# A change to a kernel

A Trainium2 kernel in raw Bass. Each change is traced through the code before it is run; then its result is given, and at the end why.

## The inputs

From the reference program:

~~~python
D_MODEL = 1024
BATCH = 1
SEQ = 256
DEPTH = 1
CHUNK = 64
N_MIXERS = 3
PLE_DIM = 256
D_FF = 4 * D_MODEL
NORM_EPS = 1e-6
SSM_GROUP = 16
SSM_GROUPS = D_MODEL // SSM_GROUP
SSM_STATE = 64
DT_MIN = 1e-3
DT_MAX = 1e-1
CONV_WIDTH = 3
FOX_HEAD_DIM = 64
FOX_HEADS = D_MODEL // FOX_HEAD_DIM
Q_BLOCK = 128
N_SSM_LAYERS = len(range(0, DEPTH, N_MIXERS))
N_CONV_LAYERS = len(range(1, DEPTH, N_MIXERS))
N_FOX_LAYERS = len(range(2, DEPTH, N_MIXERS))
DEPTH_2 = 2
GRID_W = 64
CTX_LEN = 256
HEAD_DIM = 64
BRANCH_WIDTH = D_MODEL // 2
FOURIER_GROUP_DIM = 64
FOURIER_GROUPS = BRANCH_WIDTH // FOURIER_GROUP_DIM
CONV_WIDTH_2 = BRANCH_WIDTH
CONV_KERNEL = 31
GQA_Q_HEADS = BRANCH_WIDTH // HEAD_DIM
GQA_GROUP = 4
GQA_KV_HEADS = GQA_Q_HEADS // GQA_GROUP
DIFF_QK_DIM = HEAD_DIM
DIFF_V_DIM = 2 * HEAD_DIM
DIFF_HEADS = BRANCH_WIDTH // DIFF_V_DIM
N_BRANCH = 4
FFN_HIDDEN = -(-8 * D_MODEL // (3 * 256)) * 256
ROPE_BASE = 10000.0
AXIS_ROT_DIM = HEAD_DIM // 2
EPS = 1e-6
def setup_inputs(seed=0):
    out = dict(first_inputs(seed))
    for name, value in second_inputs(seed + 1).items():
        if name != "x":
            out[name + "_2"] = value
    return out
def setup_inputs(seed=0):
    import zlib
    import numpy as np
    out = dict(_drawn_inputs(seed))
    spreads = {}
    factors = {'norm_ple': 8.0,
     'ssm_lam_re': 8.0,
     'ssm_lam_im': 2.874,
     'ssm_log_dt': 2.889,
     'ssm_b_re': 3.976,
     'ssm_b_im': 3.963,
     'ssm_c_re': 4.088,
     'ssm_c_im': 3.996,
     'norm_mix_2': 8.0,
     'conv_b_2': 8.0,
     'conv_ln_g_2': 8.0,
     'conv_ln_b_2': 8.0,
     'q_norm_2': 8.0,
     'k_norm_2': 8.0,
     'lam_q1_2': 4.267,
     'lam_k1_2': 3.067,
     'lam_q2_2': 3.862,
     'lam_k2_2': 5.504,
     'diff_norm_2': 8.0,
     'norm_ffn_2': 6.947,
     'final_norm_2': 2.908}
    for name, (base, spread) in spreads.items():
        noise = np.random.default_rng([zlib.crc32(name.encode()), seed]).standard_normal(out[name].shape)
        drawn = base * np.exp(spread * noise) if base else spread * noise
        out[name] = __import__('jax').numpy.asarray(drawn.astype(out[name].dtype))
    for name, factor in factors.items():
        out[name] = (out[name] * factor).astype(out[name].dtype)
    return out
~~~

## The kernel

This version passes the check below. Parts that the changes do not touch are left out, as marked.

~~~python
from contextlib import ExitStack
import numpy as np
import concourse.bass as bass
from concourse import mybir
F32 = mybir.dt.float32
F32R = mybir.dt.float32r
I32 = mybir.dt.int32
ALU = mybir.AluOpType
ACT = mybir.ActivationFunctionType
AX_X = mybir.AxisListType.X
P = 128
D = 1024
KD = D // P
SEQ = 256
CTX = 256
# ... lines 16 to 18 left out
GROUPS, GH, STATE = 64, 16, 64
CH = 8
NCH = SEQ // CH
PAIRS = GROUPS // 2
LAYERS = 2
BW = 512
TAPS = 31
# ... lines 26 to 71 left out
    def __init__(self, name, n, body, src, kts, cols, units=1):
        self.name, self.n, self.body, self.src, self.units = name, n, body, src, units
        self.kts, self.cols = kts, cols
        self.halves = None
def build(nc, A, out, spill):
    ctx = ExitStack()
    with ctx:
# ... lines 79 to 104 left out
        xh = sb("xh", [P, KD, SEQ + CTX], F32R)
        xl = sb("xl", [P, KD, SEQ + CTX], F32R)
# ... lines 107 to 111 left out
        gb = ctx.enter_context(nc.psum_tensor("gb", [P, 4, 512], F32))
        mb = ctx.enter_context(nc.psum_tensor("mb", [P, 4, 512], F32))
# ... lines 114 to 149 left out
        E = part_d("E", [P, PAIRS, 2, CH, GH])
# ... lines 151 to 160 left out
        gain = at("gain", [P, PAIRS, GH], F32, offset=u_at)[0]
        s_at = part_d.mark[0]
        S = part_d("S", [P, NCH, 2, PAIRS])
# ... lines 164 to 192 left out
        pr2 = part_2("pr2", [P, 2, 1024])
# ... lines 194 to 213 left out
        mix = part_2("mix", [P, KD, SEQ + CTX])
        lamv = at("lamv", [P, 4, 2 * 64], F32, offset=hid_at)[0]
        beside(part_2, 0)
        brh = part_2("brh", [P, 4, SEQ + CTX], F32R)
# ... lines 218 to 230 left out
        dqTh = z3("dqTh", [P, 4, SEQ + CTX], F32R)
        beside(z3, 0)
        dqTl = z3("dqTl", [P, 4, SEQ + CTX], F32R)
# ... lines 234 to 241 left out
        dq = at("dq", [P, 4, BW], F32, offset=x_at)[0]
# ... lines 243 to 311 left out
        s_xh = sem("operand_hi")
        s_xl = sem("operand_lo")
# ... lines 314 to 320 left out
        s_xn = sem("x_normed")
# ... lines 322 to 375 left out
        s_mx = sem("mixed_pair_complete")
        s_mh = sem("mixed_hi")
        s_ml = sem("mixed_lo")
# ... lines 379 to 416 left out
        for l in range(LAYERS):
            win, wf = A["w_in_2"][l], [A[n][l] for n in ("w_four_2", "w_conv_2", "w_gqa_2", "w_diff_2")]
            f1, f3, f2, wo = A["w_ffn1_2"][l], A["w_ffn3_2"][l], A["w_ffn2_2"][l], A["w_out_2"][l]
# ... lines 420 to 468 left out
        GROUPS_ADA = ((0, 14), (14, 24), (24, 36), (36, 40), (40, 44), (44, 48))
# ... lines 470 to 500 left out
        def home(n, T):
            o = HOME.get(n, 0) if T == SEQ else 0
            return slice(o, o + T)
# ... lines 504 to 523 left out
        def layer_T(l):
            return SEQ + CTX if l == 0 else SEQ
        def load(sp, g):
# ... lines 527 to 538 left out
            else:
# ... lines 540 to 545 left out
                sp.dma_start(rawv(g % RING, p.kts[j], p.cols), p.src(it, j)).then_inc(landed[g % RING], 16)
# ... lines 547 to 572 left out
        def ada_copy(act, i):
            act.wait_ge(ada_used, GROUPS_ADA[i][1])
            act.wait_ge(s_at, i)
            nc.scalar.copy(adat[:, :], ada_acc[i]).then_inc(s_ac, 1)
# ... lines 577 to 590 left out
        def _(sp):
# ... lines 592 to 609 left out
            for g in range(2):
                sp.dma_start(gain[64 * g:64 * g + 64, :, :], rowg[g].partition_broadcast(64)).then_inc(s_Bn, 16)
# ... lines 612 to 643 left out
            for g in range(BEFORE_ZEROS, len(RINGSEQ)):
# ... lines 645 to 649 left out
                for l in range(LAYERS):
                    here = x[:, :, 0:layer_T(l)]
                    if g == L2[l]["zf"].g[1]:
                        sp.wait_ge(s_xf, l + 1)
                        sp.dma_start(spill[:, :, 0:layer_T(l)], here).then_inc(s_xs, 16)
                    if g == L2[l]["b", 3].g[6]:
                        sp.wait_ge(s_xs, 16 * (l + 1))
                        sp.wait_ge(s_ott, l + 1)
                        sp.dma_start(here, spill[:, :, 0:layer_T(l)]).then_inc(s_xd, 16)
# ... lines 659 to 670 left out
        def wait_drained(eng, p, it, j, more=0):
# ... lines 672 to 681 left out
        def two(t, slot, T):
            return t[:, slot, 0:2 * T].rearrange("p (b t) -> p b t", b=2)
        def split_hi(act, g, h):
# ... lines 685 to 689 left out
            nc.scalar.copy(split_half(wh, p, j, h), raw_half(p, it, j, h)).then_inc(hi_ready, 1)
# ... lines 691 to 700 left out
        def gemm_act(act, p, evac, before=None, tail=None, split_first=True):
# ... lines 702 to 727 left out
        def pair_tanh(act, p, T, th=th):
# ... lines 729 to 734 left out
        NORMS = [(1, SEQ, True), (1, SEQ, True)]
# ... lines 736 to 742 left out
        def squares_act(act, n, ring):
            T = SEQ if n == 2 else NORMS[n][1]
            act.wait_ge(s_sp, SIX[n])
            if n == 5:
# ... lines 747 to 749 left out
                nc.scalar.activation(ring[:, 1, 0:T], x[:, 7, 0:T], ACT.Square).then_inc(s_sq, 1)
            else:
                act.wait_ge(s_xr, LAST[n])
                nc.scalar.activation(ring[:, 0:2, 0:T], x[:, 6:8, 0:T], ACT.Square).then_inc(s_sq, 1)
        def norm_act(act, n, src, ring, ready=None):
            kt, T, _ = NORMS[n]
            for k in range(kt):
# ... lines 757 to 759 left out
                nc.scalar.activation(ring[:, k % 4, 0:T], src(k), ACT.Square).then_inc(s_sq, 1)
# ... lines 761 to 797 left out
        def norm_pe(pe, n, ring, dg, late=None, blocks=()):
# ... lines 799 to 859 left out
        def rsqrt_beside(T1, ms, y, yp, t, wide=None, last=None):
# ... lines 861 to 866 left out
            for i in range(3):
# ... lines 868 to 870 left out
                if i == 2 and wide is not None:
# ... lines 872 to 874 left out
                step(v.scalar_tensor_tensor(yp if i < 2 else y if last is None else last, t, 1.5, y,
# ... lines 876 to 879 left out
        def rms_head_dve(dve, T1, n, dg, count, eps):
            kt, T, _ = NORMS[n]
# ... lines 882 to 914 left out
        def weigh(T1, ring, f):
            v = nc.vector
            for i in range(2):
                src = ring[:, (2 if f < 2 else 0) + i, 0:SEQ]
                T1.wait()
                if f + i == 0:
                    T1.add(v.tensor_scalar(wsq[:, :], src, gsq[:, 0, 1:2], None, ALU.mult))
                else:
                    T1.add(v.scalar_tensor_tensor(wsq[:, :], src, gsq[:, f + i, 1:2], wsq[:, :],
                                                  ALU.mult, ALU.add))
        def squares(T1, ring, f, nf, ts, more=None):
# ... lines 926 to 929 left out
            a = slice(2 + f % 2, 2 + f % 2 + nf)
            xs = x[:, f:f + nf, ts]
            dst = ring[:, a, ts] if f < 2 else ring[:, f % 2:f % 2 + nf, ts]
            T1.wait()
            T1.add(nc.vector.tensor_tensor(dst, xs, xs, ALU.mult))
            if more is not None:
                more(T1, ring, f)
            if f < 2:
                return
            T1.wait()
            ins = nc.vector.tensor_tensor(ring[:, a, ts], ring[:, a, ts], dst, ALU.add)
            if f + nf == 6:
                ins.then_inc(s_sp, 1)
            else:
# ... lines 944 to 973 stand in the diff
                    ins.then_inc(s_xn, 1)
                if k:
# ... lines 976 to 982 stand in the diff
                            ins = nc.vector.scalar_tensor_tensor(lo, src, shift(k - 1, i), hi,
                                                                 ALU.add, ALU.subtract)
                        if i < len(parts(T)) - 1:
                            T1.add(ins)
                    ins.then_inc(s_xl, 1)
        def vec(col):
# ... lines 989 to 1043 left out
        LAG = 2
# ... lines 1045 to 1093 left out
        def grouped_act(act, l):
            mine = pairs(l)
            def copies(n, e):
# ... lines 1097 to 1100 left out
                nc.scalar.copy(gprobt[:, (2 * g + e) % 4, 0:nk(n)], mb[:, n % 2, 0:nk(n)]).then_inc(s_tc, 1)
            for i in range(len(mine) + LAG + 1):
# ... lines 1103 to 1108 left out
                if i >= LAG + 1:
                    n0 = mine[i - LAG - 1][0]
# ... lines 1111 to 1113 left out
                    nc.scalar.copy(brh[:, h // 2, t * P:t * P + P], mb[:, 2 + g % 2, 0:P]).then_inc(s_gh, 1)
        def grouped_dve(dve, D1, l):
            mine = pairs(l)
            v = nc.vector
            for i in range(len(mine) + LAG + 2):
# ... lines 1119 to 1123 left out
                if i >= LAG + 2:
                    n0 = mine[i - LAG - 2][0]
# ... lines 1126 to 1128 left out
                    v.tensor_tensor(brl[:, h // 2, t * P:t * P + P], mb[:, 2 + g % 2, 0:P],
                                    brh[:, h // 2, t * P:t * P + P].bitcast(F32), ALU.subtract).then_inc(s_gl, 1)
# ... lines 1131 to 1169 left out
        def diff_act(act, l):
            mine = items(l, "d")
            for i in range(len(mine) + 3):
# ... lines 1173 to 1177 left out
                if 2 <= i < len(mine) + 2:
# ... lines 1179 to 1182 left out
                    nc.scalar.copy(probt[:, n % 2, 0:nk(n)], mb[:, n % 2, 0:nk(n)]).then_inc(s_tc, 1)
                if i >= 3:
# ... lines 1185 to 1187 left out
                    nc.scalar.copy(dq[:, t, h * P:h * P + P], mb[:, 2 + n % 2, 0:P]).then_inc(s_on, 1)
# ... lines 1189 to 1212 left out
        def heads_act(act, l, name, nt):
            p = L2[l][name]
            def evac(it, j):
                multiplied(act, p, it, j)
                nc.scalar.copy(gkv[:, 0:nt, j * 256:(j + 1) * 256], tview(p, j, nt)).then_inc(drained[unit(p, j)[0]], 1)
# ... lines 1218 to 1264 left out
        def wide_act(act, l, name, nt, more=None, ahead_of=None):
            p = L2[l][name]
            def evac(t):
                tile_multiplied(act, p, nt, t)
                src, done = tile_view(p, t), t % 2
                if name == "gq":
                    e_i = [a.rearrange("p (i e d) -> p e i d", i=4, e=2) for a in (gq[:, t], mb[:, t], tmpg[:, t % 2])]
                    src = src.rearrange("p (e i d) -> p e i d", i=4, e=2)
# ... lines 1273 to 1279 left out
                elif name == "zf":
                    if t % 2 == 0:
                        nc.scalar.copy(zf[:, t, :], src).then_inc(s_zc, 1)
# ... lines 1283 to 1306 left out
        def X2(n, T):
            return lambda j, k: (xh[:, k, home(n, T)], xl[:, k, home(n, T)])
        def XM(T):
            return lambda j, k: (brh[:, k, home("layer", T)], brl[:, k, home("layer", T)]) if k < 4 else X2("layer", T)(j, k)
        def XB(n, T, hi=brh, lo=brl, place="layer"):
            return lambda j, k: (hi[:, k, home(place, T)], lo[:, k, home(place, T)]) if j % 2 else X2(n, T)(j, k)
# ... lines 1313 to 1316 left out
        def layer_pe(pe, l):
            q, T = L2[l], layer_T(l)
            nt = T // P
            n0 = 2 + 3 * l
            if l:
                norm_pe(pe, n0, sqr2, dg2, blocks=ada_tail["ffn2_01"])
# ... lines 1323 to 1329 left out
            gemm_pe(pe, q["cv"], T, X2(n0, T), first_use(pe, s_xl, op0[n0]), last_modulation, THREE)
            wide_pe(pe, l, "zf", nt)
            def dft_tokens(s_):
                if s_ == 0:
                    pe.wait_ge(s_tab, 16)
                    pe.wait_ge(s_mod, (3, 5)[l])
                else:
                    pe.wait_ge(s_brh, 4 * (BRN[l][0] - nt // 2 + s_))
                    pe.wait_ge(s_brl, 4 * (BRN[l][0] - nt // 2 + s_))
                wait_drained(pe, q["zf"], 0, s_, 1)
                for f in range(4):
                    for g in range(2):
                        for par in range(2):
                            z = zf[:, 2 * s_ + par, f * P + 64 * g:f * P + 64 * g + 64]
# ... lines 1344 to 1349 left out
            def dft_groups(s_):
                pe.wait_ge(s_d1c, 2 * l + s_ + 1)
# ... lines 1352 to 1364 left out
            gemm_pe(pe, q["b", 0], T, XB(n0, T), branch4(pe, l, 0))
            transposes_pe(pe, l, "g", 0, 5)
            grouped_pe(pe, l)
            gemm_pe(pe, q["b", 2], T, XB(n0, T, place=None), branch4(pe, l, 2))
            wide_pe(pe, l, "dq", nt)
            pe.wait_ge(s_cy, l + 1)
            for f in range(4):
                ins = nc.tensor.matmul(mb[:, 1, 0:T], ones[:, :], cy[:, f, 0:T], start=(f == 0), stop=(f == 3))
            ins.then_inc(s_cm, 1)
            wide_pe(pe, l, "dk", 4)
            pe.wait_ge(s_cc, 4 * l + 4)
            norm_sums_pe(pe, n0 + 1, sqr2)
            wide_pe(pe, l, "dv", 4, between=lambda: norm_spread_pe(pe, n0 + 1, dg2))
            pe.wait_ge(s_cz, 4 * l + 4)
# ... lines 1379 to 1386 stand in the diff
            def selected(l, i):
                if l and i == 1:
                    ada_block(pe, ada_tail["out1"][3])
                if i == (1, 3)[l]:
                    ada_select(pe, IN_NORM[q["wo"].name])
            for half in range(2):
                for i in range(1 + half):
                    gemm_pe(pe, q["f1", half, i], T, X2(n0 + 2, T), None if half else first_use(pe, s_xl, op0[n0 + 2]),
                            (lambda i: selected(l, i)) if half == 0 else None,
                            lead=() if half else THREE)
                ffn2_pe(pe, q["f2", half], T, FL[l][half], final_transposes if half and l == LAYERS - 1 else None)
        def final_transposes(it, j):
            p = L2[LAYERS - 1]["f2", 1]
            i = 4 * it + j
            for k in ([i - 1] if i else []) + ([KD - 1] if i == KD - 1 else []):
                wait_drained(nc.tensor, p, k // 4, k % 4, 1)
                for a in range(2):
                    dst = gb[:, 1, a * P:a * P + P] if k == KD - 1 else mb[:, 2 * a + k // 4, (k % 4) * P:(k % 4) * P + P]
                    ins = nc.tensor.transpose(dst, x[:, k, a * P:a * P + P], ident)
                if k in (3, 6, 7):
                    ins.then_inc(s_ot, 1)
        def first_use(pe, sem_, n):
            def need(it, j, k):
# ... lines 1410 to 1420 stand in the diff
                        pe.wait_ge(s_brl, 4 * BRN[l][b])
            return need
        BRN, n_ = [], 0
        for l in range(LAYERS):
            row = {}
            for b in (0, 1, 3):
                n_ += (layer_T(l) // SEQ if b == 0 else 1)
# ... lines 1428 to 1431 left out
        def tlist(l, kind):
            nt = layer_T(l) // P
            if kind == "g":
                return [(gkv, gkTh[:, :], gkTl[:, :], 0, 4, 1.0)] + \
                    [(gq, brh[:, f, :], brl[:, f, :], f * P, nt, 0.125) for f in range(4)]
            both = [((dq, dqTh[:, f, :], dqTl[:, f, :], f * P, nt, 0.125),
                     (dk, brh[:, f, :], brl[:, f, :], f * P, 4, 1.0)) for f in range(4)]
# ... lines 1439 to 1446 left out
        def transposes_pe(pe, l, kind, i0, i1):
            if i0 == 0:
                pe.wait_ge(s_qn, 2 * l + (1 if kind == "g" else 2))
            for i in range(i0, i1):
                src, hi, lo, w, ntk, _ = tlist(l, kind)[i]
# ... lines 1452 to 1454 left out
                for t in range(ntk):
                    ins = nc.tensor.transpose(mb[:, i % 4, t * P:t * P + P], src[:, t, w:w + P], ident)
                ins.then_inc(s_qt, 1)
        def transposes_act(act, l, kind, i0, i1):
            for i in range(i0, i1):
                src, hi, lo, w, ntk, scale = tlist(l, kind)[i]
                act.wait_ge(s_qt, TN[l, kind] + i + 1)
                nc.scalar.activation(hi[:, 0:ntk * P], mb[:, i % 4, 0:ntk * P], ACT.Copy, scale=scale)\
                    .then_inc(s_qtc, 1)
        def transposes_dve(dve, l, kind, i0, i1):
            for i in range(i0, i1):
                src, hi, lo, w, ntk, scale = tlist(l, kind)[i]
                dve.wait_ge(s_qtc, TN[l, kind] + i + 1)
                nc.vector.scalar_tensor_tensor(lo[:, 0:ntk * P], mb[:, i % 4, 0:ntk * P], scale,
                                               hi[:, 0:ntk * P].bitcast(F32), ALU.mult, ALU.subtract)\
                    .then_inc(s_qtl, 1)
        def back_pe(pe, l, o):
            nt = layer_T(l) // P
            pe.wait_ge(s_oh, l + 1)
            for f in range(4):
                for t in range(nt):
                    ins = nc.tensor.transpose(mb[:, f, t * P:t * P + P], o[:, t, f * P:f * P + P], ident)
            ins.then_inc(s_ott, 1)
        def ffn2_pe(pe, p, T, pairs, after=None):
            def turn(it):
                for j in range(p.body):
# ... lines 1481 to 1483 left out
                    for k in range(kt):
# ... lines 1485 to 1490 left out
                        XH, XL = fhh[:, k, home("layer", T)], fhl[:, k, home("layer", T)]
# ... lines 1492 to 1496 left out
                    if after is not None:
                        after(it, j)
            for it in range(p.n // p.body):
                turn(it)
        def layer_act(act, l):
            q, T = L2[l], layer_T(l)
            nt = T // P
            n0 = 2 + 3 * l
            operand_act(act, n0, sqr2, shift_of(l, 0), (lambda: ada_copy(act, 4)) if l else None)
# ... lines 1506 to 1516 left out
            def dft_copy(s_):
                act.wait_ge(s_d1, 2 * l + s_ + 1)
                nc.scalar.copy(dft1[:, :, :].rearrange("p a (m q) -> p a q m", q=2),
                               mb[:, :, :].rearrange("p b (a q m) -> p (b a) q m", a=2, q=2)).then_inc(s_d1c, 1)
            def dft_hi(s_):
                act.wait_ge(s_d2, 2 * l + s_ + 1)
                if s_ == 0 and l:
                    act.wait_ge(mm_done, 2 * q["zf"].m0)
                for f in range(4):
                    nc.scalar.copy(brh[:, f, b0(l) + s_ * SEQ:b0(l) + (s_ + 1) * SEQ], mb[:, f, 0:SEQ]).then_inc(s_brh, 1)
# ... lines 1527 to 1540 left out
            def conv_squares():
                norm_act(act, n0 + 1, lambda k: cy[:, k, 0:T], sqr2,
# ... lines 1543 to 1547 left out
            wide_act(act, l, "dq", nt)
            act.wait_ge(s_cy, l + 1)
            wide_act(act, l, "dk", 4, conv_squares)
            wide_act(act, l, "dv", 4, ahead_of=conv_tanh)
            transposes_act(act, l, "d", 0, 4)
            diff_act(act, l)
            for f in range(4):
                act.wait_ge(s_cs, 4 * l + f + 1)
                nc.scalar.mul(brh[:, f, home("layer", T)], cy[:, f, 0:T], 0.5).then_inc(s_brh, 1)
            gemm_act(act, q["b", 1], pair_tanh(act, q["b", 1], T, th2))
# ... lines 1558 to 1566 stand in the diff
                if (it, j) == (1, 3):
                    mixed_hi(4, 6)
            gemm_act(act, q["b", 3], pair_tanh(act, q["b", 3], T, th2), before)
            mixed_hi(6, KD)
            gemm_act(act, q["wo"], lambda it, j: None, tail=lambda: squares_act(act, n0 + 2, sqr2))
            operand_act(act, n0 + 2, sqr2, shift_of(l, 24), None if l else lambda: ada_copy(act, IN_NORM["out0"]))
            for half in range(2):
# ... lines 1574 to 1579 left out
                else:
                    gemm_act(act, q["f2", half], lambda it, j: None,
                             tail=(lambda: squares_act(act, n0 + 3, sqr2)) if half else None)
            act.wait_ge(s_res, 4 + l)
        def final_view(a, part):
            return (mb[:, 2 * a, :], mb[:, 2 * a + 1, 0:3 * P], gb[:, 1, a * P:a * P + P])[part]
# ... lines 1586 to 1588 left out
        def square_final_part(part):
            nc.scalar.wait_ge(s_ot, part + 1)
            for a in range(2):
                if part + a:
                    nc.scalar.wait_ge(s_oc, 2 * part + a)
                src = final_view(a, part)
                nc.scalar.activation(osq[:, 0:src.shape[1]], src, ACT.Square, accum_out=fsum[:, a, part:part + 1])\
# ... lines 1596 to 1598 left out
        def ffn1_act(act, l, half, i, T):
            p, n0 = L2[l]["f1", half, i], ffn_pair0(l, half, i)
            t0 = 4 * 2 * i if half else 0
            def evac(it, j):
                if l and half == 0 and it == 0 and j == 3:
                    ada_copy(act, IN_NORM["out1"])
                pair = it * 2 + j // 2
                if j % 2 == 0:
                    multiplied(act, p, it, j)
                    nc.scalar.activation(two(th2, (j // 2) % 2, T), gview(p, j, T), ACT.Tanh, scale=0.5)\
                        .then_inc(s_ft, 1)
                else:
                    if half and i == 0 and j == 1 and it == 0:
                        act.wait_ge(mm_done, 2 * (L2[l]["f2", 0].m0 + 8))
                    act.wait_ge(s_fp, it * 2 + (n0 + j // 2 + 1))
                    nc.scalar.mul(fhh[:, slice(it * 4 + t0 + 2 * (j // 2), it * 4 + t0 + 2 * (j // 2) + 2), home("layer", T)], two(pr2, (j // 2) % 2, T), 0.5)\
                        .then_inc(s_fh, 1)
            trips = p.n // p.body
            for it in range(trips):
                for j in range(p.body):
                    nxt = ahead(p, it, j)
                    if nxt is not None:
                        split_hi(act, nxt, 0)
# ... lines 1622 to 1627 stand in the diff
            for f in range(4):
                nc.scalar.activation(dqTh[:, f, home("layer", T)], mb[:, f, 0:T], ACT.Copy, scale=dgain[:, l:l + 1])\
                    .then_inc(s_brh, 1)
        def modulation_part(dve, D1, i):
            n0, n1 = GROUPS_ADA[i]
            l = n0 // ADA
            c0, nb = 2 * (n0 - ADA * l), n1 - n0
            dve.wait_ge(s_at, i + 1)
            src = ada_out[i].rearrange("p (h r) -> p h r", h=2)[:, :, 0:2 * nb].rearrange("p h (b s) -> p h b s", s=2)
            bias = vecs[:, V_BADA + 48 * l + c0:V_BADA + 48 * l + c0 + 2 * nb].rearrange("p (b h) -> p h b", h=2)
            for h in range(2):
                D1.add(nc.vector.tensor_tensor(mod[:, l, c0 + h:c0 + 2 * nb:2, :], src[:, h, :, :],
# ... lines 1640 to 1673 left out
        def layer_dve(dve, D1, l):
            q, T = L2[l], layer_T(l)
            nt, ns = T // P, T // SEQ
            n0 = 2 + 3 * l
# ... lines 1678 to 1683 left out
            norm_dve(dve, D1, n0, gain_of(l, 0), sqr2, dg2, shift=shift_of(l, 0))
# ... lines 1685 to 1691 left out
            else:
                dve.wait_ge(s_xl, op0[n0 + 1])
# ... lines 1694 to 1698 left out
            for pair in range(2):
                j = 2 * pair
                wait_drained(dve, p, 0, j, 1)
                multiplied(dve, p, 0, j + 1)
                for i in range(2):
                    ins = v.scalar_tensor_tensor(upad[:, 2 * pair + i, 0:ns, pad:pad + SEQ],
                                                 two(th2, pair, T)[:, i, :].rearrange("p (s t) -> p s t", s=ns), 1.0,
# ... lines 1706 to 1742 left out
            def rotate(t_, w, tmp2, into=None):
                dve.wait_ge(s_tab, 16)
                nh = w // 64
                for t in range(2):
# ... lines 1747 to 1754 left out
                    o = a if into is None else into[:, t, 0:w].rearrange("p (h e d) -> p h e d", e=2, d=32)
# ... lines 1756 to 1759 left out
            def grouped_heads():
                all_drained(dve, q["gq"])
                here = gq if ns == 2 else mb
                yield from head_norm(here, BW, nt, qkg[:, l, 0, :], tmpg, squared=ns == 1)
                yield from rotate(here, BW, tmpg, into=None if ns == 2 else gq)
            def tap_steps():
                for k in range(TAPS):
                    for f in range(4):
# ... lines 1768 to 1773 left out
                        else:
# ... lines 1775 to 1777 left out
                            src, dst = m if k > FROM_PSUM else a, m if FROM_PSUM <= k < TAPS - 1 else a
                            D1.add(v.scalar_tensor_tensor(dst, u, w, src, ALU.mult, ALU.add))
# ... lines 1780 to 1783 left out
            FROM_PSUM = (TAPS_FIRST + TAPS_ZF + TAPS_EARLY + TAPS_DFT + 3 * TAPS_0) // 4
# ... lines 1785 to 1787 left out
            def dft_lo(s_):
                n = (BRN[l][0] - ns + s_) * 4
                for f in range(4):
                    dve.wait_ge(s_brh, n + f + 1)
                    v.tensor_tensor(brl[:, f, b0(l) + s_ * SEQ:b0(l) + (s_ + 1) * SEQ], mb[:, f, 0:SEQ],
                                    brh[:, f, b0(l) + s_ * SEQ:b0(l) + (s_ + 1) * SEQ].bitcast(F32), ALU.subtract).then_inc(s_brl, 1)
# ... lines 1794 to 1821 left out
            def beside_0(pair):
                if pair == 3:
                    return
                for _ in range(HEAD_STEPS if pair < 2 else 99):
                    if next(heads_of_q, 1):
                        break
                taps(TAPS_0)
                if pair == 2:
                    D1.wait()
                    dve.sem_inc(s_qn, 1)
            def mixed_lo(k0, k1):
# ... lines 1833 to 1839 stand in the diff
                p = q["b", b]
                for it in range(2):
                    for j in range(0, 4, 2):
                        s_, pair = (j // 2) % 2, 2 * it + j // 2
                        wait_drained(dve, p, it, j, 1)
                        if b == 3 and pair == 2:
                            mixed_lo(0, 4)
                        if b == 3 and pair == 3:
# ... lines 1848 to 1859 stand in the diff
                            between(pair)
            branch_dve(0, beside_0)
            transposes_dve(dve, l, "g", 0, 2)
            grouped_dve(dve, D1, l)
            dve.wait_ge(s_gl, pair_index(items(l, "g")[-1]) + 1)
            taps(TAPS_2)
            branch_dve(2, lambda pair: taps(TAPS_2 if pair < 3 else 0))
# ... lines 1867 to 1869 left out
            all_drained(dve, q["dq"])
            rotating = rotate(dq, BW, tmpd)
# ... lines 1872 to 1879 left out
            rms_head_dve(dve, D1, n0 + 1, dg2, BW, LN_EPS)
# ... lines 1881 to 1884 left out
            dve.wait_ge(s_rb, n0 + 2)
# ... lines 1886 to 1900 left out
            for f in range(4):
                dve.wait_ge(s_brh, n + f + 1)
                v.scalar_tensor_tensor(brl[:, f, home("layer", T)], cy[:, f, 0:T], 0.5, brh[:, f, home("layer", T)].bitcast(F32),
                                       ALU.mult, ALU.subtract).then_inc(s_brl, 1)
            def merge_heads():
                for t in range(nt):
                    a = dq[:, t, :].rearrange("p (h d) -> p h d", d=P)
# ... lines 1908 to 1916 left out
                for t in range(nt):
                    a = dq[:, t, :].rearrange("p (h d) -> p h d", d=P)
# ... lines 1919 to 1926 left out
            branch_dve(1, lambda pair: [next(merging, None) for _ in range(3)])
# ... lines 1928 to 1953 left out
            for half in range(2):
                for i in range(1 + half):
                    p, f0 = q["f1", half, i], ffn_pair0(l, half, i)
                    t0 = 4 * 2 * i if half else 0
                    for it in range(p.n // p.body):
                        for j in range(0, p.body, 2):
                            pair, s_ = f0 + 2 * it + j // 2, (j // 2) % 2
                            if half == 0 and it == 1 and j == 0:
                                modulation_part(dve, D1, IN_NORM[q["wo"].name])
                            dve.wait_ge(s_ft, pair + 1)
# ... lines 1964 to 1971 left out
                            dve.wait_ge(s_fh, pair + 1)
                            t = t0 + 4 * it + j
                            v.scalar_tensor_tensor(fhl[:, t:t + 2, home("layer", T)], two(pr2, s_, T), 0.5,
                                                   fhh[:, t:t + 2, home("layer", T)].bitcast(F32),
                                                   ALU.mult, ALU.subtract).then_inc(s_fl, 1)
# ... lines 1977 to 1985 left out
                nc.vector.scalar_tensor_tensor(dqTl[:, f, home("layer", T)], mb[:, f, 0:T], dgain[:, l:l + 1],
                                               dqTh[:, f, home("layer", T)].bitcast(F32), ALU.mult, ALU.subtract)\
                    .then_inc(s_brl, 1)
        @block.scalar
        def _(act):
# ... lines 1991 to 1996 left out
            nc.scalar.copy(sm[:, 0:3, :], mb[:, 1, 0:96].rearrange("p (a q) -> p a q", a=3)).then_inc(s_lc, 1)
# ... lines 1998 to 2024 left out
            nc.scalar.copy(x[:, :, 0:SEQ], gb[:, :, :].rearrange("p b (k t) -> p (b k) t", k=2)).then_inc(s_x1, 1)
            def f_row_zero(r):
# ... lines 2027 to 2029 left out
                for ri in range(2):
                    nc.scalar.copy(Fg[r][:, :, ri, 0, :], Bb[:, ri, 8 * r:8 * r + 8, :]).then_inc(s_F0, 1)
            act.wait_ge(s_fp5, 1)
            nc.scalar.copy(fac[:, :], gb[:, 3, 0:NCH]).then_inc(s_fac, 1)
# ... lines 2034 to 2036 left out
            nc.scalar.copy(Ct[:, 0, :, 0:GH], gb[:, 1, :].rearrange("p (q h) -> p q h", h=GH)).then_inc(s_Ctc, 1)
            nc.scalar.mul(Ct[:, 1, :, 0:GH], gb[:, 2, :].rearrange("p (q h) -> p q h", h=GH), -1.0).then_inc(s_Ctc, 1)
            act.wait_ge(s_vt, 1)
            nc.scalar.copy(vecs[:, :], gb[:, 1, 0:480]).then_inc(s_vc, 1)
# ... lines 2041 to 2069 left out
            for b in range(2):
                nc.scalar.copy(lags[:, b, :, :], mb[:, b, :].rearrange("p (q h) -> p q h", h=GH)).then_inc(s_Kc, 1)
# ... lines 2072 to 2084 left out
            def gelu_hi(d):
                act.wait_ge(s_yg, d + 1)
                nc.scalar.mul(xh[:, d, home("glu", SEQ)], gl[:, d % 2, 3, :], 0.5).then_inc(s_xh, 1)
# ... lines 2088 to 2097 left out
            def relu(it, j):
# ... lines 2099 to 2102 left out
                nc.scalar.copy(hidh[:, slice(it * 8 + 2 * j, it * 8 + 2 * j + 2), :], two(pr, j % 2, SEQ)).then_inc(s_rq, 1)
# ... lines 2104 to 2107 left out
            nc.scalar.copy(pth[:, :, :], gb[:, 3, :].rearrange("p (k t) -> p k t", k=2)).then_inc(s_ph, 1)
# ... lines 2109 to 2131 left out
        def _(pool):
# ... lines 2133 to 2175 left out
            def e_half(r, ri):
                q = slice(8 * r, 8 * r + 8)
# ... lines 2178 to 2181 left out
                dst = E[:, 8 * r:8 * r + 8, ri, :, :]
                P1.add(g_.tensor_tensor(dst, pj[0], lw[ri], ALU.mult))
                pstep(g_.tensor_tensor(tmp, pj[1], lw[1 - ri], ALU.mult))
                pstep(g_.tensor_tensor(dst, dst, tmp, (ALU.add, ALU.subtract)[ri]))
# ... lines 2186 to 2190 left out
            for s_ in range(2):
                o = V_C + 8 * s_
                pstep(g_.tensor_scalar(sc[:, :, 30 + s_], sc[:, :, 30 + s_], 0.5, 0.5, ALU.mult, ALU.add))
                pstep(g_.tensor_tensor(sc[:, :, 30 + s_], sc[:, :, 30 + s_], vecs[:, o:o + 8], ALU.mult))
# ... lines 2195 to 2203 left out
            for p in phases:
                if p is L2[0]["cv"]:
# ... lines 2206 to 2218 left out
                def turn(it, p=p):
                    for j in range(p.body):
                        m = p.m0 + j
                        if p is p_glu and it == 0 and j < EARLY_GLU:
                            continue
                        if p is p_glu and it == 0 and j == EARLY_GLU:
                            pool.wait_ge(w_ready, 2 * EARLY_GLU)
                        if j == 2 and it == 0:
                            for l in range(LAYERS):
                                if p is L2[l]["b", 2]:
                                    grouped_pool(pool, l)
                                if p is L2[l]["b", 1]:
                                    diff_pool(pool, l, P1)
                        for h in range(2):
                            pool.wait_ge(hi_ready, it * (2 * p.body) + (2 * m + h + 1))
                            nc.gpsimd.tensor_tensor(split_half(wl, p, j, h), raw_half(p, it, j, h),
                                                    split_half(wh, p, j, h).bitcast(F32), ALU.subtract)\
                                .then_inc(w_ready, 1)
                for it in range(p.n // p.body):
# ... lines 2238 to 2244 stand in the diff
                return nc.tensor.matmul(o, L[:, k, :], XH, start=False, stop=sp_)
            def leading():
                for j in sorted(set(j for j, b in lead)):
                    wait_drained(pe, p, 0, j)
                if T > 256 and p.name in AFTER_NORM:
                    pe.wait_ge(s_ac, IN_NORM[AFTER_NORM[p.name]] + 1)
                pe.wait_ge(w_ready, 2 * (p.m0 + lead[-1][0]) + lead[-1][1] + 1)
                kt = p.kts[0]
                for k in range(kt):
                    need(0, 0, k)
                    XH, XL = X(0, k)
                    for j, b in lead:
                        ins = products(gview(p, j, T)[:, b, :], split_half(wh, p, j, b), split_half(wl, p, j, b), k,
                                       XH, XL, k == 0 and (b == 0 or T > 256),
                                       k == kt - 1 and ((j, 1 - b) not in lead or b == 1 or T > 256))
                        if k == kt - 1:
                            ins.then_inc(mm_done, 1)
            def turn(it):
                for j in range(p.body):
# ... lines 2264 to 2266 left out
                    if it == 0 and j == 0 and lead:
                        leading()
                    if kb == 0 and (it or (j, 0) not in lead):
                        wait_drained(pe, p, it, j)
                    g = gview(p, j, T)
                    for b in range(2):
                        if it == 0 and (j, b) in lead:
                            continue
                        pe.wait_ge(w_ready, it * (2 * p.body) + (2 * m + b + 1))
                        H, L = split_half(wh, p, j, b), split_half(wl, p, j, b)
                        for k in range(kt):
                            if need is not None and b == 0:
                                need(it, j, k)
                            XH, XL = X(j, kb * kt + k)
# ... lines 2281 to 2286 stand in the diff
                    if after is not None:
                        after(i)
            for it in range(p.n // p.body):
                turn(it)
            if p.name not in IN_NORM:
                for n in ada_tail.get(p.name, ())[0:3]:
                    ada_block(pe, n)
        @block.tensor
        def _(pe):
# ... lines 2296 to 2349 left out
            lo_, hi_ = slice(0, 64), slice(64, 128)
# ... lines 2351 to 2370 left out
            def k_products(i):
                banks = (gb[:, 1:3, :], mb[:, 2:4, :])[i]
# ... lines 2373 to 2439 left out
            def operand(n):
                def need(it, j, k):
                    if j == 0 and it == 0:
                        pe.wait_ge(s_xl, 8 * n + k + 1)
# ... lines 2444 to 2464 left out
            def operand_p(it, j, k):
                if it == 0:
                    if j == 0:
                        pe.wait_ge(s_xl, 16 + k + 1)
# ... lines 2469 to 2493 left out
        def _(dve):
# ... lines 2495 to 2520 left out
            src = sm[:, 9, :]
            for cc in (c1, c2, c3):
                step(v.scalar_tensor_tensor(sm[:, 5, :], sm[:, 10, :], -cc, src, ALU.mult, ALU.add))
                src = sm[:, 5, :]
# ... lines 2525 to 2690 left out
            def gelu_lo(d):
                dve.wait_ge(s_xh, d + 1)
                v.scalar_tensor_tensor(xl[:, d, home("glu", SEQ)], gl[:, d % 2, 3, :], 0.5,
                                       xh[:, d, home("glu", SEQ)].bitcast(F32),
                                       ALU.mult, ALU.subtract).then_inc(s_xl, 1)
# ... lines 2696 to 2729 left out
            def hid_turn(it):
                for j in range(p_m1.body):
# ... lines 2732 to 2734 left out
                    v.tensor_tensor(two(pr, s, SEQ), two(th, s, SEQ), two(th, s, SEQ), ALU.mult).then_inc(s_r, 1)
# ... lines 2736 to 2769 left out
            for a, h in FINAL:
                for part in range(h, 2 * h + 1):
                    src = final_view(a, part)
# ... lines 2773 to 2786 left out
def kernel(**inputs):
# ... lines 2788 to 2791 left out
    for name in _INS + ["consts"]:
        a = np.ascontiguousarray(shape_constants() if name == "consts" else inputs[name])
        arrays[f"in_{name}"] = a
        A[name] = nc.dram_tensor(f"in_{name}", a.shape, mybir.dt.from_np(a.dtype), kind="ExternalInput").ap()
# ... lines 2796 to 2800 left out
~~~

## The check

Each version is built for the chip and then run in the instruction-level simulator with its race detector on. The run must end, and the outputs must be finite and agree with the reference within bounds. A version can fail by a data race, a semaphore race, a deadlock, NaN or inf, wrong values, a read of memory that it has not written, or a refusal by the build. The simulator fills memory that was never written with NaN and refuses most reads of bytes that still belong to an earlier tile. The race detector takes semaphore waits and drains, with what follows from them, as order. Queue order serves between TensorE's matmuls and transposes, except in the row-tile case below; on another engine it does not order a compute instruction's write after an earlier compute instruction's read, whatever the distance. It also counts as data races, when nothing orders them, two engines on one PSUM bank and 32-partition quadrant, reads included; two matmuls from different row tiles of one tiling mode into one bank and quadrant; and two Pool instructions in which different Q7 cores both read or both write the same 16 partitions, the cores being counted from each operand's start partition. A wait on an engine's compute instruction covers its earlier compute instructions. Most reads of SBUF or PSUM bytes last written under another tensor's name are refused, padding included.

## Change 1, to the kernel above

~~~diff
--- before.py
+++ after.py
@@ -944,30 +944,41 @@
                 T1.add(ins)
         def parts(T):
             return [slice(0, SEQ)] if T == SEQ else [slice(0, SEQ), slice(SEQ, SEQ + CTX)]
+        def operand_ring(n, ring):
+            if n == 2:
+                return lambda k, part: ring[:, k % 4, part]
+            if NORMS[n][1] > SEQ:
+                return lambda k, part: mb[:, 1 + k % 3, part]
+            banks = (1, 3) if n == 0 else (1, 2)
+            return lambda k, part: mb[:, banks[k // 2 % 2], SEQ * (k % 2):SEQ * (k % 2) + SEQ]
         def operand_act(act, n, ring, shift=None, between=None):
             _, T, _ = NORMS[n]
+            tile = operand_ring(n, ring)
             for k in range(KD):
                 if k == 1 and between is not None:
                     between()
                 act.wait_ge(s_xn, op0[n] - KD + k + 1)
                 if shift is None:
-                    nc.scalar.copy(xh[:, k, home(n, T)], ring[:, k % 4, 0:T]).then_inc(s_xh, 1)
+                    nc.scalar.copy(xh[:, k, home(n, T)], tile(k, slice(0, T))).then_inc(s_xh, 1)
                 else:
                     for i, part in enumerate(parts(T)):
                         dst = xh[:, k, home(n, T) if T == SEQ else part]
-                        ins = nc.scalar.activation(dst, ring[:, k % 4, part], ACT.Identity,
+                        ins = nc.scalar.activation(dst, tile(k, part), ACT.Identity,
                                                    bias=shift(k, i))
                     ins.then_inc(s_xh, 1)
         def norm_dve(dve, T1, n, gain, ring, dg, shift=None):
             _, T, _ = NORMS[n]
+            tile = operand_ring(n, ring)
             if n == 2:
                 first_rms_dve(dve, T1)
             else:
                 rms_dve(dve, T1, n, dg, D, EPS)
             for k in range(KD + 1):
                 if k < KD:
+                    if n != 2 and k > 2:
+                        dve.wait_ge(s_xl, op0[n] + k - 2)
                     for i, part in enumerate(parts(T)):
-                        ins = nc.vector.scalar_tensor_tensor(ring[:, k % 4, part], x[:, k, part], gain(k, i),
+                        ins = nc.vector.scalar_tensor_tensor(tile(k, part), x[:, k, part], gain(k, i),
                                                              mb[:, 0, part], ALU.mult, ALU.mult)
                         if i < len(parts(T)) - 1:
                             T1.add(ins)
@@ -976,7 +987,7 @@
                     dve.wait_ge(s_xh, op0[n] + k)
                     for i, part in enumerate(parts(T)):
                         here = home(n, T) if T == SEQ else part
-                        src, hi, lo = ring[:, (k - 1) % 4, part], xh[:, k - 1, here].bitcast(F32), xl[:, k - 1, here]
+                        src, hi, lo = tile(k - 1, part), xh[:, k - 1, here].bitcast(F32), xl[:, k - 1, here]
                         if shift is None:
                             ins = nc.vector.tensor_tensor(lo, src, hi, ALU.subtract)
                         else:
@@ -1379,8 +1390,9 @@
             transposes_pe(pe, l, "d", 0, 4)
             diff_pe(pe, l)
             gemm_pe(pe, q["b", 1], T, XB(n0, T), branch4(pe, l, 1))
-            gemm_pe(pe, q["b", 3], T, XB(n0, T, dqTh, dqTl), branch4(pe, l, 3, lambda: back_pe(pe, l, dq)))
-            gemm_pe(pe, q["wo"], T, XM(T), first_use(pe, s_ml, 8 * l), lead=THREE)
+            gemm_pe(pe, q["b", 3], T, XB(n0, T, dqTh, dqTl), branch4(pe, l, 3),
+                    middle=lambda: back_pe(pe, l, dq))
+            gemm_pe(pe, q["wo"], T, XM(T), first_use(pe, s_ml, 8 * l), lead=THREE[0:2])
             if l == 0:
                 wait_drained(pe, q["wo"], 0, 2, 1)
             norm_pe(pe, n0 + 2, sqr2, dg2, blocks=ada_tail[q["wo"].name][0:4 - l])
@@ -1410,11 +1422,9 @@
                 if it == 0 and j == 0:
                     pe.wait_ge(sem_, n + k + 1)
             return need
-        def branch4(pe, l, b, before=None):
+        def branch4(pe, l, b):
             def need(it, j, k):
                 if it == 0 and j == 1 and k == 0:
-                    if before is not None:
-                        before()
                     if b == 2:
                         pe.wait_ge(s_gl, pair_index(items(l, "g")[-1]) + 1)
                     else:
@@ -1558,9 +1568,10 @@
             def mixed_hi(k0, k1):
                 for k in range(k0, k1):
                     act.wait_ge(s_mx, 4 * l + k // 2 + 1)
-                    nc.scalar.mul((brh if k < 4 else xh)[:, k, home("layer", T)], mix[:, k, 0:T], 0.5).then_inc(s_mh, 1)
+                    nc.scalar.mul((brh if k < 4 else xh)[:, k, home("layer", T)], mixed_pair(l, k // 2)[:, k % 2, :], 0.5)\
+                        .then_inc(s_mh, 1)
             def before(it, j):
-                if (it, j) == (0, 1):
+                if (it, j) == (0, 0):
                     back_act(act, l)
                 if (it, j) == (1, 1):
                     mixed_hi(0, 4)
@@ -1622,6 +1633,10 @@
                     evac(it, j)
                     if nxt is not None:
                         split_hi(act, nxt, 1)
+        def mixed_pair(l, pair):
+            if layer_T(l) == SEQ:
+                return mb[:, pair, :].rearrange("p (b t) -> p b t", b=2)
+            return mb[:, 2 * (pair % 2):2 * (pair % 2) + 2, :]
         def back_act(act, l):
             T = layer_T(l)
             act.wait_ge(s_ott, l + 1)
@@ -1833,7 +1848,8 @@
                 for k in range(k0, k1):
                     dve.wait_ge(s_mh, 8 * l + k + 1)
                     hi, lo = (brh, brl) if k < 4 else (xh, xl)
-                    v.scalar_tensor_tensor(lo[:, k, home("layer", T)], mix[:, k, 0:T], 0.5, hi[:, k, home("layer", T)].bitcast(F32),
+                    v.scalar_tensor_tensor(lo[:, k, home("layer", T)], mixed_pair(l, k // 2)[:, k % 2, :], 0.5,
+                                           hi[:, k, home("layer", T)].bitcast(F32),
                                            ALU.mult, ALU.subtract)\
                         .then_inc(s_ml, 1)
             def branch_dve(b, between=None):
@@ -1848,12 +1864,12 @@
                             mixed_lo(4, 6)
                         multiplied(dve, p, it, j + 1)
                         dst = mix[:, 2 * pair:2 * pair + 2, 0:T]
-                        prod = dst if b == 0 else two(pr2, s_, T)
+                        prod = dst if b == 0 else mixed_pair(l, pair) if b == 3 else two(pr2, s_, T)
                         v.scalar_tensor_tensor(prod, two(th2, s_, T), 1.0, gview(p, j + 1, T), ALU.add, ALU.mult)\
                             .then_inc(drained[unit(p, j + 1)[0]], 1)
                         wait_drained(dve, p, it, j + 1, 1)
                         if b == 3:
-                            v.tensor_tensor(dst, dst, prod, ALU.add).then_inc(s_mx, 1)
+                            v.tensor_tensor(prod, dst, prod, ALU.add).then_inc(s_mx, 1)
                         elif b:
                             D1.add(v.tensor_tensor(dst, dst, prod, ALU.add))
                         if between is not None:
@@ -2238,7 +2254,7 @@
                     turn(it)
         THREE = ((0, 0), (0, 1), (1, 0))
         AFTER_NORM = {"ffn1_000": "out0", "conv1": "ffn2_01", "ffn1_100": "out1"}
-        def gemm_pe(pe, p, T, X, need=None, after=None, lead=()):
+        def gemm_pe(pe, p, T, X, need=None, after=None, lead=(), middle=None):
             def products(o, H, L, k, XH, XL, st, sp_):
                 nc.tensor.matmul(o, H[:, k, :], XH, start=st, stop=False)
                 nc.tensor.matmul(o, H[:, k, :], XL, start=False, stop=False)
@@ -2281,6 +2297,8 @@
                             ins = products(g[:, b, :], H, L, k, XH, XL, kb == 0 and k == 0,
                                            kb == p.units - 1 and k == kt - 1)
                         ins.then_inc(mm_done, 1)
+                        if middle is not None and it == 0 and j == 0 and b == 0:
+                            middle()
                     i = it * p.body + j
                     if (p.name, i) in ada_after:
                         ada_block(pe, ada_after[p.name, i])
~~~

### Trace

1. The diff in order.
- `operand_ring`: for n≠2, normalised tiles move from the SBUF ring to `mb`. At T=512 the bank is 1+k%3. At T=256 two tiles share a bank, in banks (1,3) for n=0 and (1,2) otherwise.
- `operand_act` and `norm_dve` use `tile(...)`. `norm_dve` gains `dve.wait_ge(s_xl, op0[n] + k - 2)` for k>2.
- Branch 3: `back_pe` moves from `branch4`'s `before` to `middle`, after (it,j,b)=(0,0,0). The `wo` lead drops (1,0).
- `mixed_hi` and `mixed_lo` read `mixed_pair`, and `back_act` moves to (0,0).
- `mixed_pair`: at T=512 it takes banks 2(pair%2) and the next; at T=256 it takes bank `pair`, 256 columns for each k.
- `branch_dve(3)` writes product and sum to `mixed_pair`.
- `gemm_pe` gains `middle`.

2. Legality. `mb` is `[P, 4, 512]` F32, so every new operand written by VectorE is 4 bytes wide. `tensor_tensor(prod, dst, prod)` has one PSUM input and one SBUF input. `scalar_tensor_tensor(tile, x, gain, mb[:, 0, part])` has one PSUM tensor input, and in the lo step `src` is PSUM while `hi` is SBUF. `scalar_tensor_tensor(prod, two(th2...), 1.0, gview)` also has a single PSUM tensor input, since `th2` is not read from `mb`. The limit of one PSUM tensor input per VectorE instruction, stated in the Trainium skill's PSUM page, is kept.

3. Operand tiles at T=512 (layer 0, n=4). k=0,1,2 take banks 1,2,3, and k=3 takes bank 1 again. Does the k=3 write meet a read of tile 0? Iteration k=1 waited `s_xh >= op0+1`, so ACT has read tile 0. The new wait is `s_xl >= op0+1`, which the lo instruction of tile 0 raises, so the DVE read is complete too. At k=4 the wait is op0+2, covering tile 1 in bank 2. At k=7 it is op0+5, and bank 2 last held tile 4. ACT on tile k and DVE on tile k-1 are always in different banks. The gain multiply reads bank 0, which no tile uses. The wide form is ordered.

4. Operand tiles at T=256. Layer 1 has `layer_T(1) = SEQ`, so norm 7 should take the last return, banks (1,2); lines 736 to 742, which fill in `NORMS`, are left out. Tile 0 is `mb[:, 1, 0:256]`, tile 1 is `mb[:, 1, 256:512]`, tiles 2 and 3 are bank 2, and tiles 4 and 5 are bank 1.
- DVE k=0: write tile 0, `s_xn` +1. `if k:` is false.
- DVE k=1: `k > 2` is false, so nothing is waited for. Tile 1 is written into bank 1, columns 256 to 511.
- ACT k=0: after `s_xn >= op0-7` it reads tile 0, bank 1, columns 0 to 255.
Does anything order ACT's read of tile 0 against DVE's write of tile 1? `dve.wait_ge(s_xh, op0[n] + k)` stands after the write of iteration 1, and ACT waits only for the first `s_xn`. Neither precedes the other. Different columns do not help: the Trainium skill's PSUM page makes a collision a matter of bank and quadrant, not address, and both instructions cover all 128 partitions.

5. The same loop a step later. After `s_xh >= op0+1`, DVE reads tile 0 for lo in bank 1 while ACT, released by tile 1's `s_xn`, reads tile 1 in bank 1. That is a read against a read on one bank, which the check also counts. Middle trip k=3: the wait `s_xl >= op0+1` is long met, and DVE writes the second half of bank 2 while ACT may be reading tile 2 in its first half. Last trips 6 and 7 repeat this. The old ring was in SBUF, where bank sharing did not arise, so the exposure is new.

6. `middle`. ACT now runs `back_act` at (0,0), waiting `s_ott >= l+1`. PE reaches `back_pe` after only half b=0 of unit 0, which needs that half's split. `branch4` at j=1 waits for `s_brl`, raised after ACT's and DVE's back steps, so PE transposes before it needs their results. The exact position of `before` in `gemm_act` is left out (702 to 727), as is the point of DVE's back step. On the printed lines no cycle appears.

7. Mixed tiles, layer 0 (T=512). Pair 0 takes banks 0,1; pair 1 banks 2,3; pair 2 banks 0,1. Before pair 2's product, `mixed_lo(0, 4)` waits up to `s_mh >= 4`, so ACT's reads of both earlier pairs are finished. What about DVE's own lo reads of banks 0,1? They increment `s_ml`, but between them and the product write DVE waits only on `s_mh` (ACT) and on `multiplied(... j + 1)` (PE). No printed wait covers those two DVE reads, and the stated rule gives no queue order to a later write on DVE. The body of `multiplied` is left out, but by its name it follows `mm_done`, and branch 3's matmuls do not wait for `s_ml`. This is a second likely race, in layer 0.

8. Mixed tiles, layer 1 (T=256). k=0 and k=1 share bank 0. `mixed_hi(0, 4)` reads k=0, increments `s_mh`, and goes on to k=1 in bank 0, its `s_mx` wait being the same as for k=0. `mixed_lo` waits only for k=0's increment, then reads bank 0. ACT and DVE can again be in one bank together. Each pair repeats the pattern.

9. `wo` lead. Dropping (1,0) sends that half through the normal `turn`, where `wait_drained` applies because `(j, 0) not in lead`. `leading()` uses `lead[-1]` = (0,1) and stays consistent. Nothing is lost here.

10. Weighing. Numbers would probably be right, since columns are disjoint and data waits stand. The faults are missing orders on PSUM. The unordered DVE reuse of banks 0,1 in layer 0's branch 3 would be met first among those traced. The shared bank of tiles 0 and 1 in a 256-column norm is the firmest, because the lines of its loops are printed and no wait separates ACT from DVE. The forecast is that the race detector stops this version.

Verdict before the run: it fails with a data race (chance of passing: 5 in 100).

### Result

The version failed with a data race.

~~~text
PsumBankConflict: PSUM bank conflict (core 0): Activation READ(mb) and the earlier DVE WRITE(mb) both use PSUM bank 5, partitions 0-31, and nothing orders them: the earlier instruction is DVE instruction #279 and engine Activation is only synchronized with DVE instructions through #278.
Prior Instruction I-18333 : DVE TensorScalarPtr out=[dt.float32@mb_set+768:[[2048, 128], [1, 256]]] in=[dt.float32@x_56_set+512:[[4096, 128], [1, 256]], dt.float32@vecs_51_set+105:[[480, 128], [1, 1]], dt.float32@mb_set:[[2048, 128], [1, 256]]] op0=AluOpType.mult reverse0=False op1=AluOpType.mult reverse1=False apply_transpose=False is_tensor_scalar_addr=False is_scalar_tensor_tensor=True is_tensor_tensor_scan=False negate_second_output=False  update:S[x_normed]++1
Current Instruction I-1079 : ACT TensorCopy wait:S[x_normed]>=1 out=[dt.float32r@xh_58_set+40:[[4096, 128], [1, 256]]] in=[dt.float32@mb_set+512:[[2048, 128], [1, 256]]]  update:S[operand_hi]++1
~~~

## Trying a fix

Step 4 found this for n=0: `mb_set+512` is tile 0, `mb_set+768` tile 1, both `mb` bank 1 (bank 5); the wait `x_normed>=1` reaches #278, the write is #279. The repair needs one bank per tile, reuse after `s_xl`, and waits for steps 7 and 8.

~~~diff
--- before.py
+++ after.py
@@ -951,5 +951,5 @@
                 return lambda k, part: mb[:, 1 + k % 3, part]
             banks = (1, 3) if n == 0 else (1, 2)
-            return lambda k, part: mb[:, banks[k // 2 % 2], SEQ * (k % 2):SEQ * (k % 2) + SEQ]
+            return lambda k, part: mb[:, banks[k % 2], part]
         def operand_act(act, n, ring, shift=None, between=None):
             _, T, _ = NORMS[n]
@@ -976,6 +976,7 @@
             for k in range(KD + 1):
                 if k < KD:
-                    if n != 2 and k > 2:
-                        dve.wait_ge(s_xl, op0[n] + k - 2)
+                    deep = 3 if T > SEQ else 2
+                    if n != 2 and k >= deep:
+                        dve.wait_ge(s_xl, op0[n] + k - deep + 1)
                     for i, part in enumerate(parts(T)):
                         ins = nc.vector.scalar_tensor_tensor(tile(k, part), x[:, k, part], gain(k, i),
@@ -1847,5 +1848,5 @@
             def mixed_lo(k0, k1):
                 for k in range(k0, k1):
-                    dve.wait_ge(s_mh, 8 * l + k + 1)
+                    dve.wait_ge(s_mh, 8 * l + 2 * (k // 2) + 2)
                     hi, lo = (brh, brl) if k < 4 else (xh, xl)
                     v.scalar_tensor_tensor(lo[:, k, home("layer", T)], mixed_pair(l, k // 2)[:, k % 2, :], 0.5,
@@ -1853,4 +1854,5 @@
                                            ALU.mult, ALU.subtract)\
                         .then_inc(s_ml, 1)
+                dve.wait_ge(s_ml, 8 * l + k1)
             def branch_dve(b, between=None):
                 p = q["b", b]
~~~

Neighbouring 256-column tiles now alternate banks, and a bank is rewritten only after the lo read of tile k-2. `mixed_lo` waits for both ACT reads of a pair and for its own reads before the banks return. All awaited increments are issued earlier, so no cycle appears. The risk is that tile 1 enters bank 2 or 3 one trip sooner and tile 6 leaves bank 1 later, beside left-out users of `mb`. A pass is more likely than not. Chance of passing: 72 in 100.

The patched version passed the check.

The run confirms the four edits together; none was tested alone, nor was the patched version run on a chip. "Step 4 found this for n=0" is false: step 4 named norm 7. The patch cures the conflict, giving up two tiles per bank. At T=512 the pairwise `s_mh` wait and the `s_ml` wait closing `mixed_lo(4, 6)` add more order than the banks need: the two tiles of a pair stand in different banks, and pair 3 does not reuse pair 2's. The risk named rested on left-out users of `mb`.

## Why change 1 failed

The deciding rule, in the check and in the Trainium skill's PSUM page, is that two engines on one bank and quadrant, with nothing to order them, conflict whatever the columns. Before the change the tiles stood in `ring[:, k % 4, part]`, which step 5 places in SBUF, so no bank was shared.

A chip is exposed too: that page measures error 1004 for ScalarE against VectorE on one bank and quadrant, even at disjoint columns, with colliding reads mostly returning wrong data. Whether the two overlap in time here was not run.

The trace in hindsight. Step 4 decided it: same loop, same missing order, same kind of shared bank. It placed the fault in norm 7 and passed over norm 0, whose T is printed as `SEQ`; norm 0 fails first.

Step 10's order, with layer 0's branch 3 first, holds only if the norm fault is confined to norm 7 of layer 1, as step 4 had it. Norm 0 comes before any layer's branch 3.

Steps 7 and 8 remain likely: the failing run stopped before them. The patched version adds order for both, with `dve.wait_ge(s_ml, 8 * l + k1)` for the reused banks and `dve.wait_ge(s_mh, 8 * l + 2 * (k // 2) + 2)` for the two tiles of one bank, so its pass does not show whether either was a fault.

Step 6 rested on left-out lines; the patched version keeps `middle`, so its pass shows no deadlock there. Step 7 guessed at the body of `multiplied`.

To carry over. When a buffer passed between VectorE and ScalarE moves from SBUF to PSUM, map each tile to its 2 KiB bank and 32-partition quadrants, and check that no two accesses by different engines, two reads included, share a bank and quadrant unless waits order them. Disjoint columns do not separate them.
